# A change to a kernel

A Trainium2 kernel in raw Bass. Each change is traced through the code before it is run; then its result is given, and at the end why.

## The inputs

From the reference program:

~~~python
D_MODEL = 1024
BATCH = 1
SEQ = 256
DEPTH = 2
D_FF = 2816
RWKV_HEADS = 8
RWKV_HEAD_DIM = 64
RWKV_WIDTH = RWKV_HEADS * RWKV_HEAD_DIM
RWKV_DECAY_RANK = 32
RWKV_A_RANK = 32
RWKV_GATE_RANK = 96
MLSTM_HEADS = 4
MLSTM_HEAD_DIM = 128
MLSTM_WIDTH = MLSTM_HEADS * MLSTM_HEAD_DIM
MLSTM_CONV = 4
MLSTM_CHUNK = 128
RWKV_COLS = 3 * RWKV_WIDTH + RWKV_DECAY_RANK + RWKV_A_RANK + RWKV_GATE_RANK
MLSTM_COLS = 4 * MLSTM_WIDTH + 2 * MLSTM_HEADS
GATE_COLS = 2 * D_MODEL
N_IN = RWKV_COLS + MLSTM_COLS + GATE_COLS
RMS_EPS = 1e-6
RWKV_GN_EPS = 64e-5
MLSTM_NORM_EPS = 1e-5
L2_EPS = 1e-12
kernel_name = 'hybrid_rwkv7_mlstm_macaron_adaln'
~~~

The reference program's inputs, by name, type and shape:

~~~text
x: float32 [1, 256, 1024]
c: float32 [1, 1024]
ada_w: float32 [2, 1024, 9216]
ada_b: float32 [2, 9216]
norm_g: float32 [2, 3, 1024]
ffn_w_in: float32 [2, 2, 1024, 5632]
ffn_w_out: float32 [2, 2, 2816, 1024]
mix_w_in: float32 [2, 1024, 5800]
rwkv_mu: float32 [2, 1696]
rwkv_w0: float32 [2, 512]
rwkv_w_up: float32 [2, 32, 512]
rwkv_a0: float32 [2, 512]
rwkv_a_up: float32 [2, 32, 512]
rwkv_g_up: float32 [2, 96, 512]
rwkv_k_k: float32 [2, 512]
rwkv_k_a: float32 [2, 512]
rwkv_r_k: float32 [2, 8, 64]
rwkv_ln_g: float32 [2, 512]
rwkv_ln_b: float32 [2, 512]
mlstm_conv_w: float32 [2, 4, 1024]
mlstm_conv_b: float32 [2, 1024]
mlstm_gate_b: float32 [2, 8]
mlstm_ln_g: float32 [2, 512]
branch_w_rwkv: float32 [2, 512, 1024]
branch_w_mlstm: float32 [2, 512, 1024]
mix_w_out: float32 [2, 1024, 1024]
final_g: float32 [1024]
~~~

## The kernel

This version passes the check below. Parts that the changes do not touch are left out, as marked.

~~~python
from contextlib import ExitStack
import numpy as np
import concourse.bass as bass
from concourse import mybir
F32 = mybir.dt.float32
ALU = mybir.AluOpType
ACT = mybir.ActivationFunctionType
AXX = mybir.AxisListType.X
P = 128
D = 1024
KT = D // P
T = 256
TT = T // P
DEPTH = 2
FF = 2816
NC = FF // P
PAIRS_FF = NC // 2
STEPS = PAIRS_FF + 1
RING_CELLS = 12
SLOT = 3 * D
FULLS = 8
END_BANKS = (1, 2, 3, 7)
RW = 512
NH = 4
C_WA = 3 * RW
C_G = C_WA + 64
C_Q = C_G + 96
C_K = C_Q + 512
C_V = C_K + 512
C_O = C_V + 512
C_IF = C_O + 512
C_GR = C_IF + 8
C_GM = C_GR + D
PROJ = [
    [(0, 256, 0), (512, 128, 256)],
    [(C_WA, 64, 0), (C_IF, 4, 64), (C_IF + 4, 4, 96), (C_G, 96, 128), (640, 128, 224)],
    [(768, 256, 0), (256, 128, 256)],
    [(384, 128, 0), (1024, 256, 128)],
    [(1280, 256, 0), (C_Q, 128, 256)],
    [(C_Q + 128, 384, 0)],
    [(C_K, 384, 0)],
    [(C_K + 384, 128, 0), (C_V, 256, 128)],
    [(C_V + 256, 256, 0), (C_O, 128, 256)],
    [(C_O + 128, 384, 0)],
]
WIDE = [max(at + w for _, w, at in block) for block in PROJ]
N_PROJ = len(PROJ)
U_GATES = NC + N_PROJ
U_BRANCH = U_GATES + KT
U_OUT = U_BRANCH + 4
# ... lines 51 to 57 stand in the diff
    last, places, held, had = [-1] * RING_CELLS, [], [], []
    def oldest(size, withheld):
        starts = [c for c in range(0, RING_CELLS, size) if not set(range(c, c + size)) & withheld]
        return min(starts, key=lambda c: max(last[c:c + size]))
    withheld = set()
    for u in range(DEPTH * USES):
        if u % USES == HELD_FROM:
            c = oldest(3, set())
            held.append(c)
            had.append(max(last[c:c + 3]))
            withheld = set(range(c, c + 3))
        if u % USES == HELD_TO:
            withheld = set()
        size = CELLS[u % USES]
        c = oldest(size, withheld)
        places.append((c, max(last[c:c + size])))
        last[c:c + size] = [u] * size
    return places, held, had
RING, HELD, HELD_BEFORE = ring_places()
PAIRS = (("k 1", 2, 0, (2, 0), (2, 128)), ("q 1", 0, 1, (5, 128), (5, 256)), ("mk 0", 2, 0, (6, 0), (6, 128)),
         ("mk 1", 0, 1, (6, 256), (7, 0)),
         ("gates 0", 0, 0, 0, None),
         ("gates 1", 2, 1, 1, None))
PAIR_NAMES = [pair[0] for pair in PAIRS]
def pair_before(label, buffers):
    i, at = PAIR_NAMES.index(label), 2 if buffers else 1
    return next((PAIR_NAMES[n] for n in reversed(range(i)) if PAIRS[n][at] == PAIRS[i][at]), None)
def pair_uses(label):
    _, _, _, top, bottom = PAIRS[PAIR_NAMES.index(label)]
    return [U_GATES + top] if bottom is None else [NC + b for b in sorted({top[0], bottom[0]})]
GATE_PLACES = (("num", 5), ("n", 8), ("a", 8), ("b", 8), ("c", 8), ("d", 8), ("e", 8), ("f", 9), ("h", 7),
               ("i", 4), ("j", 5), ("k", 5), ("tail", 13))
GATE_BANK = (2, 3, 6, 7, 6, 7, 6, 7)
def gate_steps(place):
    first = 32
    for name, n in GATE_PLACES:
        if name == place:
            return range(first, first + n)
        first += n
BLOCK = 512
WIDE_BLOCK = 1024
UNITS = 4
def ada_blocks(l, half):
    if half == 0:
        return [(l, 2 * D + n * WIDE_BLOCK) for n in range(2 if l else 0, 6)]
    return [(l, 8 * D)] + [(l + 1, n * WIDE_BLOCK) for n in range(4) if l + 1 < DEPTH]
ROW_TILES = 6
SUMS_BEFORE = {}
for _l in range(DEPTH):
    for _half in range(2):
        for _p in range(1, PAIRS_FF):
            SUMS_BEFORE[_l, _half, "up", _p] = len(SUMS_BEFORE)
        for _p in range(PAIRS_FF):
            SUMS_BEFORE[_l, _half, "down", _p] = len(SUMS_BEFORE)
T_BATCHES = ((0, 3), (3, 7), (7, 10), (10, 11))
ADA_BEFORE = {}
for _l in range(DEPTH):
    for _half in range(2):
        ADA_BEFORE[_l, _half] = sum(len(ada_blocks(l, h)) for l in range(DEPTH) for h in range(2)
                                    if (l, h) < (_l, _half))
ADA_PLACES = [("up", s, 1.0 if s == 1 else 1.9) for s in range(1, STEPS - 2)] + \
    [("down", p, 0.6 if p in (0, 3) else 1.1) for p in range(8)]
def units_at(l, half, kind, i):
    n, total = UNITS * len(ada_blocks(l, half)), sum(w for _, _, w in ADA_PLACES)
    before, done = 0.0, []
    for k, j, w in ADA_PLACES:
        if (k, j) == (kind, i):
            done = [int(n * b / total + 0.5) for b in (before, before + w)]
        before += w
    return range(*done) if done else range(0)
DECAY = float(np.exp(-0.5))
RMS_EPS = 1e-6
GN_EPS = 64e-5
ML_EPS = 1e-5
L2_EPS = 1e-12
NEG = -1e30
R_ADA, R_NORM, ROWS_A = 0, 72, 96
RB_MU, RB_MUWA, RB_MUG, RB_W0, RB_A0, RB_KK, RB_KA, RB_RK, RB_LNG, RB_LNB = 0, 12, 13, 14, 18, 22, 26, 30, 34, 38
RB_CW, RB_CB, RB_MLG, RB_BI, ROWS_B = 42, 74, 82, 86, 87
N_PARAM_DMAS = 20
class Steps:
    def __init__(self, name, numbers, sem):
        self.name, self.sem = name, sem
        self.known = numbers.get(name)
        self.numbers = numbers
        self.count = 0
        self.layer = None
        self.labels = {}
    def step(self, label=None, layer=None):
        self.count += 1
        if label is not None:
            key = (self.layer if layer is None else layer, label)
            assert key not in self.labels, key
            self.labels[key] = self.count
        return self.sem, 1
    def close(self):
        self.numbers[self.name] = self.labels
    def at(self, l, label):
        if self.known is None:
            return self.sem, 1
        return self.sem, self.known[(l, label)]
    def last(self, l=None):
        return self.sem, self.count
def trunk(nc, numbers, x_in, c_in, ada_w, ada_b, norm_g, ffn_w_in, ffn_w_out, mix_w_in, rwkv_mu, rwkv_w0,
          rwkv_w_up, rwkv_a0, rwkv_a_up, rwkv_g_up, rwkv_k_k, rwkv_k_a, rwkv_r_k, rwkv_ln_g, rwkv_ln_b,
          conv_w, conv_b, gate_b, mlstm_ln_g, branch_r, branch_m, w_out, final_g, out):
    with ExitStack() as ctx:
        def sb(name, shape):
            return ctx.enter_context(nc.sbuf_tensor(name, shape, F32))
        def sem(name):
            return ctx.enter_context(nc.semaphore(name))
        def view(flat, *shape):
            names = "abcd"[:len(shape)]
            return flat.rearrange("p (" + " ".join(names) + ") -> p " + " ".join(names),
                                  **dict(zip(names, shape)))
# ... lines 173 to 222 left out
        t_sums = view(y_both[:, :, :].rearrange("p a b -> p (a b)"), 4, 4, P)
        def carve(*shape):
            size = int(np.prod(shape))
            flat = arena[:, taken[0]:taken[0] + size]
            taken[0] += size
            assert taken[0] <= 16128, taken[0]
            return view(flat, *shape)
        w_sums = carve(2, 4, 4, 2 * P)
        hidT = carve(NC, T)
        t_first = carve(3, 4, P)
        t_last = carve(4, P)
        parts = [raw[:, 4 * q:4 * q + 4, 1:T + 1] for q in range(2)]
        sil = raw[:, 8:12, 1:T + 1]
        out_parts = raw[:, 0:8, 1:P + 1]
        d_sums = view(arena[:, 4096:8192], 2, 4, 4, P)
        t_hid = [t_first[:, p] for p in range(3)] + [t_sums[:, n] for n in range(4)] + \
            [t_first[:, p] for p in range(3)] + [t_last]
        y_r, y_m = y_both[:, 0:4, :], y_both[:, 4:8, :]
        def group_set(flat):
            return (view(flat[:, 0:1024], 2, TT, 2, P), view(flat[:, 1024:1536], 2, T),
                    view(flat[:, 1536:2048], 2, T), view(flat[:, 2048:3072], 2, 2, T))
        taken[0] = 0
        set_0 = carve(3072)
        v_tm = carve(4, TT, P)
        b_tm = carve(4, TT, P)
        region = taken[0]
        k_tm = carve(4, TT, P)
        az = carve(16, P)
        chain = taken[0]
        taken[0] = region
        layer_sets = [[group_set(set_0), group_set(ring[:, 1024 * held:1024 * held + SLOT])] for held in HELD]
        conv_in = carve(8, T + 3)
        qk_flat = carve(8 * T)
        rows_m = carve(6, T)
        wk = carve(4, P)
        c_aug = carve(NH, 129)
        q_in = carve(4, P)
        prep = taken[0]
        v_aug = carve(TT, NH, 129)
        sig_o = carve(4, T)
        e_t = carve(8, P)
        qk = view(qk_flat, 8, T)
        taken[0] = prep
        sw, cum, aa, kk, kp, d_neg = (carve(2, T) for n in range(6))
        taken[0] = chain
        mrb = carve(16, 64)
        o64 = carve(16, 32)
        mk = carve(16, P)
        xf = carve(16, 64)
        small = taken[0]
        px = carve(2, 16, 32)
        pt, xt, o32 = (carve(16, 32) for n in range(3))
        taken[0] = small
        uz = carve(16, P)
        h_s = carve(12, 64)
        qt = view(set_0[:, 1024:2048], 8, P)
        gt_s = view(set_0[:, 2048:2560], 8, 64)
        s_s = view(set_0[:, 2560:3072], 8, 64)
        diag = view(o64.rearrange("p a b -> p (a b)"), 8, 64)
        y_squares = view(mrb.rearrange("p a b -> p (a b)"), 2, 8, 64)
        ada_first = view(arena[:, 2048:2048 + 6 * 4 * BLOCK], 6, 4, BLOCK)
        out_sums = view(arena[:, 6144:6144 + 3 * 2048], 3, 4, 4, P)
        merged_sums = view(arena[:, 3072:5120], 4, 4, P)
        final_diag = view(raw[:, :, :].rearrange("p a b -> p (a b)")[:, 0:D], KT, P)
        scaled = view(arena[:, 0:KT * (T + 1)], KT, T + 1)
        quarters = view(xn[:, :, :].rearrange("p a b -> p (a b)"), 2, 4, 2, P)
        in_sums = view(ada_stage[:, :, :, :].rearrange("p a b c -> p (a b c)"), 2, 4, 4, P)
        in_t_sums = view(arena[:, 3072:5120], 4, 4, P)
        in_parts = view(xn[:, 1, 0:5 * P], 5, P)
        gate_parts = view(xn[:, 0, 0:4 * P], 4, P)
        shift_tmp = view(xn[:, 0, 0:512], 2, T)
        y_tmp = layer_sets[0][0][2]
        branch_gates = view(ada_stage[:, :, :, :].rearrange("p a b c -> p (a b c)"), KT, 2, T)
        merged = view(xn[:, :, :].rearrange("p a b -> p (a b)"), KT, T)
        yn_r = xn[:, :, 0:512]
        yn_m = xn[:, :, 512:1024]
        ps = ctx.enter_context(nc.psum_tensor("ps", [P, 8, 512], F32))
        def quad(b):
            return view(ps[:, b, :], 4, P)
        def duo(b):
            return view(ps[:, b, :], 2, T)
        slot_full = [sem(f"slot_full{s}") for s in range(FULLS)]
        slot_free = sem("slot_free")
        ada_full = [sem(f"ada_full{s}") for s in range(2)]
        first_full = [sem(f"first_full{s}") for s in range(6)]
        half_full = sem("half_full")
        ada_done = sem("ada_done")
        c_full = sem("c_full")
        x_full = sem("x_full")
        g_full = sem("g_full")
        params_full = sem("params_full")
        stored = sem("stored")
        gu_ready = sem("gu_ready")
        sil_ready = sem("sil_ready")
        hid_ready = sem("hid_ready")
        w_summed = sem("w_summed")
        t_summed = sem("t_summed")
        h_summed = sem("h_summed")
        x_products = sem("x_products")
        z_products = sem("z_products")
        x_copied = sem("x_copied")
        z_copied = sem("z_copied")
        parts_ready = sem("parts_ready")
        PE = Steps("pe_done", numbers, sem("pe_done"))
        DV = Steps("dve_done", numbers, sem("dve_done"))
        AC = Steps("act_done", numbers, sem("act_done"))
        PO = Steps("pool_done", numbers, sem("pool_done"))
        def slot(l, use, size=SLOT):
            at = 1024 * RING[l * USES + use][0]
            return ring[:, at:at + size]
        def full_of(l, use):
            return slot_full[(l * USES + use) % FULLS]
        def t_sums_done(l, name):
            return 4 * (1 + [(None, "start"), (0, "mixer"), (0, "half 1"), (1, "mixer")].index((l, name)))
        def landed(l, use):
            u = l * USES + use
            return full_of(l, use), 16 * sum(FILL[n % USES] for n in range(u % FULLS, u + 1, FULLS))
        def tile_weights(l, place):
            b, at = place
            return view(slot(l, NC + b, 8 * WIDE[b]), 8, WIDE[b])[:, :, at:at + P]
        def pair_weights(l, label):
            _, _, _, top, bottom = PAIRS[PAIR_NAMES.index(label)]
            if bottom is None:
                w = view(slot(l, U_GATES + top, 2048), 2, 8, P)
                return w[:, 0], w[:, 1]
            return tile_weights(l, top), tile_weights(l, bottom)
        def parts_of(label):
            if label == "gates 0":
                return gate_parts, gate_parts[:, 3, :]
            if label == "gates 1":
                return in_parts, in_parts[:, 3, :]
            return in_parts, in_parts[:, 3 + PAIR_NAMES.index(label) % 2, :]
        def up_use(half, p):
            return half * (NC + N_MIX) + p
        def down_use(half, p):
            return half * (NC + N_MIX) + PAIRS_FF + p
        def up_banks(p):
            return (0, 1, 2) if p % 2 else (4, 5, 6)
        def pairs_before(l, half, p):
            return (2 * l + half) * (PAIRS_FF - 1) + p - 1
        def up_weights(l, half, p):
            return view(slot(l, up_use(half, p), 4096), 8, 2, 2 * P)
        def down_weights(l, half, p):
            return view(slot(l, down_use(half, p), 2048), 2, 2, 4, P)
        def steps_before(l, half):
            return (2 * l + half) * STEPS
        def first_rows(col, n):
            return ada_w[0, n * 512:n * 512 + 512, col:col + BLOCK].rearrange("(k p) n -> p k n", p=P)
        def unit_rows(l, col, n):
            return ada_w[l, n * 256:n * 256 + 256, col:col + WIDE_BLOCK].rearrange("(k p) n -> p k n", p=P)
        def wide_stage(v):
            return view(ada_stage[:, v % 2].rearrange("p a b -> p (a b)"), 2, WIDE_BLOCK)
        def t_hid_done(l, half, p):
            batch = next(n for n, (_, end) in enumerate(T_BATCHES) if p < end)
            return 4 * ((2 * l + half) * len(T_BATCHES) + batch + 1)
        block = ctx.enter_context(nc.Block())
        @block.sync
        def _(sp):
            waited = [0]
            def room(l, use):
                u, before = l * USES + use, RING[l * USES + use][1]
                if before >= 0:
                    sp.wait_ge(slot_free, before + 1)
                waited[0] = max(waited[0], before + 1)
                assert u < FULLS or waited[0] >= u - FULLS + 1, u
            def ffn(l, half):
                win = ffn_w_in[l:l + 1, half, :, :].rearrange("a (k p) (g n) -> p (a k) g n", p=P, g=2)
                for p in range(PAIRS_FF):
                    use, col = up_use(half, p), 2 * P * p
                    room(l, use)
                    rows = slice(KT // 2 if l == half == p == 0 else 0, KT)
                    for g in range(2):
                        sp.dma_start(up_weights(l, half, p)[:, rows, g, :], win[:, rows, g, col:col + 2 * P])\
                          .then_inc(full_of(l, use), 16)
                for p in range(PAIRS_FF):
                    use, row = down_use(half, p), 2 * P * p
                    room(l, use)
                    sp.dma_start(view(slot(l, use, 2048), 2, D),
                                 ffn_w_out[l:l + 1, half, row:row + 2 * P, :].rearrange("a (c p) n -> p (a c) n", p=P))\
                      .then_inc(full_of(l, use), 16)
            sp.dma_start(rows_c[:, :], c_in.rearrange("a (k p) -> (a k) p", p=P)).then_inc(c_full, 16)
            sp.dma_start(xn[:, :, :], x_in.rearrange("b (t p) d -> p (b t) d", p=P)).then_inc(x_full, 16)
            for u in (4, 5, 2, 3, 6, 7):
                sp.dma_start(ada_first[:, u - 2], first_rows(u // 2 * BLOCK, u % 2))\
                  .then_inc(first_full[u - 2], 16)
                if u == 5:
                    win = ffn_w_in[0:1, 0, :, :].rearrange("a (k p) (g n) -> p (a k) g n", p=P, g=2)
                    for g in range(2):
                        sp.dma_start(up_weights(0, 0, 0)[:, 0:KT // 2, g, :], win[:, 0:KT // 2, g, 0:2 * P])\
                          .then_inc(half_full, 16)
            for l in range(DEPTH):
                ll = bass.ds(l, 1)
                ffn(l, 0)
                win = mix_w_in[ll, :, :].rearrange("a (k p) n -> p (a k) n", p=P)
                for b, pieces in enumerate(PROJ):
                    use = NC + b
                    room(l, use)
                    dst = view(slot(l, use, 8 * WIDE[b]), 8, WIDE[b])
# ... lines 421 to 441 stand in the diff
                    sp.dma_start(view(slot(l, use, 2048), 8, 256),
                                 w_out[ll, :, n * 256:n * 256 + 256].rearrange("a (k p) n -> p (a k) n", p=P))\
                      .then_inc(full_of(l, use), 16)
                ffn(l, 1)
            for t in range(TT):
                for n in range(2):
                    sp.wait_ge(*(AC if n else DV).at("end", f"out {t} {n}"))
                    sp.dma_start(out[0, t * P:t * P + P, n * 512:n * 512 + 512], xn[:, t, n * 512:n * 512 + 512])\
                      .then_inc(stored, 16)
            sp.wait_ge(stored, TT * 2 * 16)
        @block.gpsimd
        def _(po):
            def fill(tile, value, label=None):
                if PO.last(None)[1]:
                    po.wait_ge(*PO.last(None))
                po.memset(tile, value).then_inc(*PO.step(label))
            def keep(tile, op, base, pattern, cm, other, label=None):
                po.wait_ge(*PO.last(None))
                po.affine_select(out=tile, in_=tile, compare_op=op, fill=other, base=base,
                                 pattern=pattern, channel_multiplier=cm).then_inc(*PO.step(label))
            for u in range(2):
                po.dma_start(ada_stage[:, u], first_rows(0, u)).then_inc(ada_full[u], 16)
            fill(ident[:, :], 0.0)
            keep(ident[:, :], ALU.not_equal, 0, [[-1, P]], 1, 1.0, "ident")
            fill(ones[:, :], 1.0, "ones")
            for n, value in enumerate((RMS_EPS, GN_EPS, ML_EPS, float(np.log(2.0 ** 8)))):
                fill(eps[:, n:n + 1], value, "eps" if n == 3 else None)
            fill(spread[:, :], 0.0)
            for q in range(4):
                keep(spread[:, :], ALU.not_equal, -32 * q, [[-1, 32]], 1, 1.0, "spread" if q == 3 else None)
            fill(rows_b[:, :], 0.0, "rows_b")
            fill(cols_m[:, :], 0.0)
            fill(raw[:, :, 0:1], 0.0)
            fill(raw_wa[:, 0:1], 0.0)
            fill(raw_g[:, 0:1], 0.0)
            fill(reset[:, :], 1.0)
            keep(view(reset[:, :], 4, 64), ALU.is_gt, 0, [[0, 4], [1, 64]], 0, 0.0)
            fill(headsum[:, :], 1.0)
            keep(headsum[:, 64:128], ALU.is_ge, -64, [[0, 64]], 1, 0.0)
            keep(headsum[:, 0:64], ALU.is_ge, 63, [[0, 64]], -1, 0.0)
            fill(ident2[:, :], 0.0)
            keep(ident2[:, :], ALU.not_equal, 0, [[-1, 64]], 1, 1.0)
            keep(ident2[:, :], ALU.not_equal, -64, [[-1, 64]], 1, 1.0)
            po.wait_ge(*PO.last(None))
            po.tensor_tensor(view(quarters_of[:, :], NH, 32), ident[:, 64:68].unsqueeze(2).broadcast_to([P, NH, 32]),
                             ident[:, 96:100].unsqueeze(2).broadcast_to([P, NH, 32]), ALU.add).then_inc(*PO.step())
            fill(neg_mask[:, :], 0.0)
            keep(neg_mask[:, :], ALU.is_ge, 0, [[1, P]], -1, NEG)
            def diagonal_blocks(tile, size):
                v = view(tile, P // size, size)
                keep(v, ALU.is_ge, 0, [[-size, P // size], [0, size]], 1, 0.0)
                keep(v, ALU.is_ge, size - 1, [[size, P // size], [0, size]], -1, 0.0)
            def of_chunks(tile):
                for c in range(2):
                    po.wait_ge(*PO.last(None))
                    rows = slice(64 * c, 64 * c + 64)
                    po.tensor_copy(tile[rows, :], full[rows, rows]).then_inc(*PO.step())
            def of_blocks(tile):
                for r in range(4):
                    po.wait_ge(*PO.last(None))
                    rows = slice(32 * r, 32 * r + 32)
                    po.tensor_copy(tile[rows, :], full[rows, rows]).then_inc(*PO.step())
            full = y_r[:, 0, 0:P]
            for n, first in enumerate((0, 1, 0)):
                fill(full, 1.0)
                keep(full, ALU.is_ge, -first, [[1, P]], -1, 0.0)
                diagonal_blocks(full, 64)
                of_chunks(mask_t[:, n, :])
            for n, size in enumerate((16, 32)):
                fill(full, 1.0)
                keep(full, ALU.is_ge, -1, [[-1, P]], 1, 0.0)
                diagonal_blocks(full, size)
                of_blocks(mask_n[:, n, :])
            po.wait_ge(*PO.last(None))
            po.tensor_tensor(mask_n[:, 1, :], mask_n[:, 1, :], mask_n[:, 0, :], ALU.subtract)\
              .then_inc(*PO.step("constants"))
            for l in range(DEPTH):
                for half in range(2):
                    if half:
                        po.wait_ge(*PE.at(l, "num"))
                        po.memset(xf[32:64, :, 0:32], 0.0).then_inc(*PO.step())
                        po.memset(xf[96:128, :, 0:32], 0.0).then_inc(*PO.step(f"xf {l}"))
                    for n, (layer, col) in enumerate(ada_blocks(l, half)):
                        for h in range(UNITS):
                            v = ADA_BEFORE[l, half] * UNITS + n * UNITS + h
                            po.wait_ge(ada_done, 4 * (v + 1) if v < 2 else 16 + 2 * (v - 1))
                            if v == 0:
                                po.wait_ge(*landed(0, up_use(0, 1)))
                            if half and n == 0:
                                po.wait_ge(*DV.at(l, "merge 3"))
                            po.dma_start(wide_stage(v), unit_rows(layer, col, h)).then_inc(ada_full[v % 2], 16)
            PO.close()
        @block.scalar
        def _(ac):
# ... lines 536 to 559 left out
            def ffn(l, half, before):
                nc.scalar.preload_act_table(ACT.Silu)
                for s in range(STEPS):
# ... lines 563 to 570 left out
                    if s == 0 and before[1] != "start":
# ... lines 572 to 574 left out
                        continue
                    if s == 1 and before[1] != "start":
# ... lines 577 to 579 left out
                        continue
                    if s < 2:
                        ac.wait_ge(gu_ready, n + 1)
                        nc.scalar.activation(sil[:, s, :], ps[:, 4 + s, 0:256], ACT.Silu).then_inc(sil_ready, 1)
                        continue
                    i, (bank_x, _, bank_z), part = pairs_before(l, half, p), up_banks(p), parts[p % 2]
                    ac.wait_ge(x_products, 3 * i + 1)
                    nc.scalar.activation(part[:, 0, :], ps[:, bank_x, 0:256], ACT.Copy).then_inc(x_copied, 1)
# ... lines 588 to 590 left out
                    nc.scalar.activation(part[:, 1, :], ps[:, bank_x, 0:256], ACT.Copy).then_inc(x_copied, 1)
                    ac.wait_ge(z_products, 2 * i + 1)
                    nc.scalar.activation(part[:, 2, :], ps[:, bank_z, 0:256], ACT.Copy).then_inc(z_copied, 1)
                    ac.wait_ge(x_products, 3 * i + 3)
                    nc.scalar.activation(part[:, 3, :], ps[:, bank_x, 0:256], ACT.Copy).then_inc(x_copied, 1)
# ... lines 596 to 601 left out
            def params_of(l, first=0, end=N_PARAM_DMAS):
                def rows(src):
                    return src.rearrange("a (r p) -> (a r) p", p=P)
                ll = slice(l, l + 1)
                params = (
                    (rows_a[R_ADA:R_ADA + 72, :], rows(ada_b[ll, :])),
                    (rows_a[R_NORM:R_NORM + 24, :], norm_g[ll, :, :].rearrange("a n (r p) -> (a n r) p", p=P)),
                    (rows_b[RB_MU:RB_MU + 12, :], rows(rwkv_mu[ll, 0:C_WA])),
                    (rows_b[RB_MUWA:RB_MUWA + 1, 0:64], rwkv_mu[ll, C_WA:C_G]),
                    (rows_b[RB_MUG:RB_MUG + 1, 0:96], rwkv_mu[ll, C_G:C_Q]),
                    (rows_b[RB_W0:RB_W0 + 4, :], rows(rwkv_w0[ll, :])),
                    (rows_b[RB_A0:RB_A0 + 4, :], rows(rwkv_a0[ll, :])),
                    (rows_b[RB_KK:RB_KK + 4, :], rows(rwkv_k_k[ll, :])),
                    (rows_b[RB_KA:RB_KA + 4, :], rows(rwkv_k_a[ll, :])),
                    (rows_b[RB_RK:RB_RK + 4, :], rwkv_r_k[ll, :, :].rearrange("a (r h) n -> (a r) (h n)", h=2)),
                    (rows_b[RB_LNG:RB_LNG + 4, :], rows(rwkv_ln_g[ll, :])),
                    (rows_b[RB_LNB:RB_LNB + 4, :], rows(rwkv_ln_b[ll, :])),
                    (rows_b[RB_CW:RB_CW + 32, :], conv_w[ll, :, :].rearrange("a w (r p) -> (a w r) p", p=P)),
                    (rows_b[RB_CB:RB_CB + 8, :], rows(conv_b[ll, :])),
                    (rows_b[RB_MLG:RB_MLG + 4, :], rows(mlstm_ln_g[ll, :])),
                    (rows_b[RB_BI:RB_BI + 1, 64:68], gate_b[ll, 0:4]),
                    (rows_b[RB_BI:RB_BI + 1, 96:100], gate_b[ll, 4:8]),
                    (up_wa[0:32, :], rwkv_w_up[ll, :, :].rearrange("a r n -> (a r) n")),
                    (up_wa[32:64, :], rwkv_a_up[ll, :, :].rearrange("a r n -> (a r) n")),
                    (up_g[:, :], rwkv_g_up[ll, :, :].rearrange("a r n -> (a r) n")),
# ... lines 627 to 645 left out
            for l in range(DEPTH):
# ... lines 647 to 664 left out
                def gates(place):
                    for s in gate_steps(place):
                        if s % 16 == 15:
                            ct = s // 16
                            ac.wait_ge(*PE.at(l, f"gates {ct}"))
                            act(branch_gates[:, ct], duo(GATE_BANK[ct]), ACT.Sigmoid, f"gates {ct}")
                def sigmoids(g):
                    ac.wait_ge(*PE.at(l, f"up w {g}"))
                    ac.wait_ge(*PE.at(l, f"up {g}"))
                    for n, (dst, rows) in enumerate(((sw, RB_W0), (aa, RB_A0))):
# ... lines 675 to 752 left out
                for ct in range(2):
                    ac.wait_ge(*DV.at(l, f"gates {ct}"))
                    act(branch_gates[:, ct], branch_gates[:, ct], ACT.Sigmoid, f"gates {ct}")
# ... lines 756 to 840 left out
        def _(dv):
# ... lines 842 to 881 left out
            def modulated(l, name):
# ... lines 883 to 885 left out
                for b in range(1, 4):
                    two, k = slice(2 * b, 2 * b + 2), 2 * b + 1
# ... lines 888 to 893 left out
            def squares(l, name):
                for b in range(2):
                    two = slice(2 * b, 2 * b + 2)
# ... lines 897 to 913 left out
            def ffn_up(l, half, before):
                for s in range(STEPS):
                    n, p = steps_before(l, half) + s, s - 1
                    if s < 2:
# ... lines 918 to 938 left out
                        continue
                    dst = hidT[:, 2 * p:2 * p + 2, :]
                    i, (bank_x, bank_w, bank_z), part = pairs_before(l, half, p), up_banks(p), parts[p % 2]
                    dv.wait_ge(x_copied, 3 * i + 3)
                    dv.wait_ge(z_copied, i + 1)
                    free(V.tensor_tensor(part[:, 0, :], part[:, 0, :], ps[:, bank_w, 0:256], ALU.add))
                    free(V.tensor_tensor(part[:, 2, :], part[:, 2, :], part[:, 3, :], ALU.add))
                    dv.wait_ge(z_products, 2 * i + 2)
                    V.tensor_tensor(part[:, 1, :], part[:, 1, :], ps[:, bank_z, 0:256], ALU.add).then_inc(parts_ready, 1)
# ... lines 948 to 955 left out
                    free(V.tensor_tensor(dst[:, :, 0:P], part[:, 0, :].rearrange("p (c n) -> p c n", c=2),
                                         ps[:, bank_x, 0:256].rearrange("p (c n) -> p c n", c=2), ALU.mult))
                    V.tensor_tensor(dst[:, :, P:T], part[:, 1, :].rearrange("p (c n) -> p c n", c=2),
                                    part[:, 2, :].rearrange("p (c n) -> p c n", c=2), ALU.mult).then_inc(hid_ready, 1)
# ... lines 960 to 996 left out
            def residual(l, half, name):
# ... lines 998 to 1007 left out
                def added(k, part, t, label=None):
                    new = x[:, k, t]
                    free(V.scalar_tensor_tensor(new, part, gate_c[:, k:k + 1], new, ALU.mult, ALU.add), label)
                for k in range(4, KT):
                    added(k, quarters[:, 1, k - 4].rearrange("p t n -> p (t n)"), slice(0, T))
                dv.wait_ge(*PE.at(l, f"P2 {half}"))
                link(l, V.tensor_tensor(c11, c11, quad(4), ALU.add))
                for k in range(4):
                    added(k, quarters[:, 0, k].rearrange("p t n -> p (t n)"), slice(0, T))
                dv.wait_ge(*PE.at(l, f"sums read {half} {PAIRS_FF - 1}"))
                dv.wait_ge(*DV.last(l))
                for k in range(4):
                    added(k, quad(5)[:, k, :], slice(P, T), f"x {name} {k // 2}" if k % 2 else None)
                dv.wait_ge(*PE.at(l, f"P4 {half}"))
                for k in range(4, KT):
                    added(k, quad(6)[:, k - 4, :], slice(0, P), f"x {name} {k // 2}" if k % 2 else None)
# ... lines 1024 to 1037 left out
            def weight_sums(l, half, p, late):
# ... lines 1039 to 1044 left out
                if not late:
                    dv.wait_ge(*landed(l, up_use(half, p)))
# ... lines 1047 to 1053 left out
            def down_sums(l, half, p):
# ... lines 1055 to 1058 left out
                dv.wait_ge(*landed(l, down_use(half, p)))
# ... lines 1060 to 1114 left out
            def half_factors(n):
                some, scales = slice(4 * n, 4 * n + 4), slice(8 + 4 * n, 12 + 4 * n)
# ... lines 1117 to 1126 left out
            def first_normed(b):
                two = slice(2 * b, 2 * b + 2)
# ... lines 1129 to 1131 left out
            for u, stage, full in ((0, ada_stage[:, 0], ada_full[0]), (1, ada_stage[:, 1], ada_full[1]),
                                   (2, ada_first[:, 0], first_full[0]), (3, ada_first[:, 1], first_full[1])):
                acc = ada_acc[:, u // 2, :]
                dv.wait_ge(full, 16)
# ... lines 1136 to 1163 left out
            for l in range(DEPTH):
# ... lines 1165 to 1210 left out
                def pair_sums(label):
# ... lines 1212 to 1214 left out
                    for use in pair_uses(label):
                        dv.wait_ge(*landed(l, use))
# ... lines 1217 to 1233 left out
                def gate_rows():
                    dv.wait_ge(*AC.at(l, "ln f"))
                    link(l, V.scalar_tensor_tensor(R[:, lf, :], R[:, fp, :], 0.0, R[:, fa, :], ALU.min, ALU.subtract))
                    for c in range(2):
                        w = slice(c * P, c * P + P)
# ... lines 1239 to 1249 left out
                def prep_first(g):
                    pair = slice(2 * g, 2 * g + 2)
# ... lines 1252 to 1273 left out
                def prep_last(g):
                    ar, bt, kt, hats = sets[g]
                    pair = slice(2 * g, 2 * g + 2)
# ... lines 1277 to 1380 left out
                for ct in range(2):
                    pair(f"gates {ct}", lambda i, ct=ct: branch_gates[:, ct, i, :])
# ... lines 1383 to 1399 left out
                def flipped(label, dst, source):
                    free(V.transpose(flat(dst), flat(source)), label)
# ... lines 1402 to 1404 left out
                def power(label):
                    dv.wait_ge(*PE.at(l, label))
                    for g in (1, 0):
                        part = px[:, 1, 8 * g:8 * g + 8]
                        if not g:
                            dv.wait_ge(*AC.at(l, f"{label} 0"))
                        free(V.tensor_tensor(part, part, view(ps[:, 2 + g, :], 8, 64)[:, :, 32:64], ALU.add), f"{label} {g}")
# ... lines 1412 to 1438 left out
                for r in range(4):
                    rows, at = slice(32 * r, 32 * r + 32), 32 * (r % 2)
# ... lines 1441 to 1491 left out
                def out_weight_sums(p):
                    use = U_OUT + p
                    w = view(slot(l, use, 2048), 8, 2, P)
                    a11, a12, a21, a22 = (w[:, k:k + 4, g, :] for g in range(2) for k in (0, 4))
                    s1, s2, s3, s4 = (out_sums[:, p, n] for n in range(4))
                    dv.wait_ge(*landed(l, use))
# ... lines 1498 to 1502 left out
                for j in range(4):
                    part = branch_gates[:, 2 * j:2 * j + 2, 1, :]
                    dv.wait_ge(*AC.at(l, f"gates {2 * j + 1}"))
                    dv.wait_ge(*PE.at(l, f"branch m {j}"))
                    free(V.tensor_tensor(part, part, duo(4 + j), ALU.mult), f"branch m {j}")
                out_weight_sums(0)
                for j in range(4):
                    two = slice(2 * j, 2 * j + 2)
                    part = branch_gates[:, two, 0, :]
                    dv.wait_ge(*PE.at(l, f"branch r {j}"))
                    link(l, V.tensor_tensor(part, part, duo(4 + j), ALU.mult))
                    link(l, V.tensor_tensor(merged[:, two, :], part, branch_gates[:, two, 1, :], ALU.add), f"merge {j}")
# ... lines 1515 to 1523 left out
                for p in range(3):
# ... lines 1525 to 1535 left out
                    for i, halves in enumerate((out_parts[:, 0:7:6, :], out_parts[:, 4:6, :])):
# ... lines 1537 to 1563 left out
        def _(pe):
# ... lines 1565 to 1575 left out
            def ahead(l, name, w0, w1, w2):
                pe.wait_ge(*DV.at(l, f"factors {name}"))
                for n, w in enumerate((w0, w1, w2)):
# ... lines 1579 to 1605 left out
            def ffn(l, half, name, before):
# ... lines 1607 to 1612 left out
                def up(s):
                    w = up_weights(l, half, 0)
                    if s == 0:
                        pe.wait_ge(*landed(l, up_use(half, 0)))
# ... lines 1617 to 1628 left out
                def up_pair(p):
# ... lines 1630 to 1636 left out
                    pe.wait_ge(*landed(l, up_use(half, p)))
# ... lines 1638 to 1673 left out
                def down_product(number, p):
# ... lines 1675 to 1681 left out
                    if number == 1:
                        pe.wait_ge(*landed(l, down_use(half, p)))
# ... lines 1684 to 1770 left out
            for l in range(DEPTH):
# ... lines 1772 to 1775 left out
                def block_of(b):
                    use = NC + b
                    pe.wait_ge(*landed(l, use))
                    return view(slot(l, use, 8 * WIDE[b]), 8, WIDE[b])
                def product(out_, w, cols, tokens=None, after=False):
                    for k in range(KT):
                        if after:
                            hT_ready(l, "half 0", k)
                        if tokens is None:
                            last = mm(out_, w[:, k, cols], hT[:, k, :], start=(k == 0), stop=(k == KT - 1))
                        else:
                            last = mm(out_, hT[:, k, tokens], w[:, k, cols], start=(k == 0), stop=(k == KT - 1))
# ... lines 1788 to 1791 left out
                def tile(bank, n, w, at, rows=P, label=None, after=False):
                    last = product(ps[0:rows, bank, n * 256:n * 256 + 256], w, slice(at, at + rows), after=after)
                    if label is not None:
                        last.then_inc(*PE.step(label))
                def pair(label, begin=True, end=True):
                    _, bank, buffer, _, _ = PAIRS[PAIR_NAMES.index(label)]
                    for use in pair_uses(label):
                        pe.wait_ge(*landed(l, use))
# ... lines 1800 to 1827 left out
                def gates(place):
                    for s in gate_steps(place):
                        ct, half, k = s // 16, s // 8 % 2, s % 8
                        use = U_GATES + ct
                        if s % 16 == 0:
                            pe.wait_ge(*landed(l, use))
                            pe.wait_ge(*(AC.at(l, f"gates {ct - 2}") if ct >= 4 else
                                         DV.at(l, "num read")))
                        w = view(slot(l, use, 2048), 2, 8, P)[:, half]
                        last = mm(duo(GATE_BANK[ct])[:, half, :], w[:, k, :], hT[:, k, :], start=(k == 0),
# ... lines 1838 to 1841 left out
                        if s % 16 == 15:
                            last.then_inc(*PE.step(f"gates {ct}"))
                            owed[0] = True
                def r_up(g):
                    for q in range(2):
                        p = 2 * g + q
                        for n, rows in enumerate((slice(0, 32), slice(32, 64))):
# ... lines 1849 to 1875 left out
                for bank, rows in ((5, slice(64, 68)), (4, slice(96, 100))):
# ... lines 1877 to 1922 left out
                def values(half, at, *tiles):
                    for t in tiles:
                        last = product(ps[:, 2 + t, half * 256:half * 256 + 256], w, slice(at, at + 256),
                                       slice(t * P, t * P + P))
# ... lines 1927 to 1934 left out
                for h in range(NH):
                    rows = slice(32 * h, 32 * h + 32)
# ... lines 1937 to 1940 left out
                for n, (row, c) in enumerate(((c_, 0), (c_, 1), (en, 0), (en, 1), (wi, 0))):
# ... lines 1942 to 1985 left out
                for ct in range(2):
                    pair(f"gates {ct}")
                    owed[0] = True
                gates("num")
                chunks = [slice(64 * c, 64 * c + 64) for c in range(2)]
# ... lines 1991 to 1997 left out
                heads = [(q, t, h, slice(64 * h, 64 * h + 64)) for q in range(4) for t in range(TT) for h in range(2)]
                quarter = [slice(32 * r, 32 * r + 32) for r in range(4)]
                def home(c, h):
                    return chunks[(c + h) % 2]
                def turned(name):
                    source = {"v": lambda q, t: raw[:, 8 + q, 1 + t * P:1 + t * P + P],
                              "b": lambda q, t: sets[q // 2][3][:, 0, q % 2, t * P:t * P + P],
                              "k": lambda q, t: sets[q // 2][3][:, 1, q % 2, t * P:t * P + P]}[name]
                    for q in range(4):
                        for t in range(TT):
                            at = 64 * (2 * q + t)
                            for h, hh in enumerate(chunks):
                                last = nc.tensor.transpose(ps[:, h, at:at + 64], source(q, t)[hh], ident[hh, hh])
# ... lines 2011 to 2025 left out
                for q, t, h, hh in heads:
                    ar, bt, kt, hats = sets[q // 2]
                    at = 64 * (2 * q + t)
                    for r, rows in enumerate(quarter):
# ... lines 2030 to 2109 left out
                for n, banks in enumerate(((3, 1), (2, 0))):
# ... lines 2111 to 2127 left out
                for q in range(4):
                    for t in range(TT):
                        for n in range(2):
                            for h, hh in enumerate(chunks):
# ... lines 2132 to 2148 left out
                def chain_step(c):
                    for q in range(4):
                        for h in range(2):
                            hh = slice(64 * h, 64 * h + 64)
# ... lines 2153 to 2160 left out
                for q in range(4):
                    for t in range(TT):
                        for n in range(2):
                            for h, hh in enumerate(chunks):
# ... lines 2165 to 2193 left out
                def branch(n, j, y, label):
                    use = U_BRANCH + 2 * n + j // 2
                    if j % 2 == 0:
                        pe.wait_ge(*landed(l, use))
                    w = view(slot(l, use, 2048), 4, 512)
# ... lines 2199 to 2221 left out
                def out_pair(p):
                    w = view(slot(l, U_OUT + p, 2048), 8, 2, P)
# ... lines 2224 to 2237 left out
                for p in range(3):
                    both, a11, a12, a22, s1, s2, s3, s4 = out_pair(p)
                    pe.wait_ge(*landed(l, U_OUT + p))
# ... lines 2241 to 2264 left out
                w = view(slot(l, U_OUT + 3, 2048), 8, 256)
                pe.wait_ge(*landed(l, U_OUT + 3))
# ... lines 2267 to 2311 left out
~~~

## The check

Each version is built for the chip and then run in the instruction-level simulator with its race detector on. The run must end, and the outputs must be finite and agree with the reference within bounds. A version can fail by a data race, a semaphore race, a deadlock, NaN or inf, wrong values, a read of memory that it has not written, or a refusal by the build. The simulator fills memory that was never written with NaN and refuses most reads of bytes that still belong to an earlier tile.

## Change 1, to the kernel above

~~~diff
--- before.py
+++ after.py
@@ -51,7 +51,8 @@
 N_MIX = N_PROJ + KT + 4 + 4
 USES = NC + N_MIX + NC
 FFN_FILL, FFN_CELLS = [2] * PAIRS_FF + [1] * PAIRS_FF, [4] * PAIRS_FF + [2] * PAIRS_FF
-FILL = FFN_FILL + [len(b) for b in PROJ] + [2] * KT + [1] * 4 + [1] * 4 + FFN_FILL
+PIECES, IN_FLIGHT = 8, 3
+FILL = FFN_FILL + [len(b) for b in PROJ] + [PIECES] * KT + [PIECES] * 2 + [1] * 2 + [1] * 4 + FFN_FILL
 CELLS = FFN_CELLS + [3] * (N_PROJ + KT + 4) + [2] * 4 + FFN_CELLS
 HELD_FROM, HELD_TO = NC + 4, U_BRANCH + 2
 def ring_places():
@@ -421,21 +422,33 @@
                     for col, width, at in pieces:
                         sp.dma_start(dst[:, :, at:at + width], win[:, :, col:col + width])\
                           .then_inc(full_of(l, use), 16)
+                def paced(use, n):
+                    full, all_landed = landed(l, use)
+                    if n >= IN_FLIGHT:
+                        sp.wait_ge(full, all_landed - 16 * (PIECES - 1 - n + IN_FLIGHT))
                 for ct in range(KT):
                     use = U_GATES + ct
                     room(l, use)
-                    for n, col in enumerate((C_GR, C_GM)):
-                        sp.dma_start(view(slot(l, use, 2048), 2, 8, P)[:, n],
-                                     win[:, :, col + ct * P:col + ct * P + P]).then_inc(full_of(l, use), 16)
+                    for n in range(PIECES):
+                        col, k = (C_GR, C_GM)[n % 2] + ct * P, slice(n // 2 * 2, n // 2 * 2 + 2)
+                        paced(use, n)
+                        sp.dma_start(view(slot(l, use, 2048), 2, 8, P)[:, n % 2, k],
+                                     win[:, k, col:col + P]).then_inc(full_of(l, use), 16)
                 for n in range(4):
                     use = U_BRANCH + n
                     cols = slice(n % 2 * 512, n % 2 * 512 + 512)
                     room(l, use)
                     if use == HELD_TO:
                         sp.wait_ge(*DV.at(l, "qt"))
-                    sp.dma_start(view(slot(l, use, 2048), 4, 512),
-                                 (branch_m, branch_r)[n // 2][ll, :, cols].rearrange("a (k p) n -> p (a k) n", p=P))\
-                      .then_inc(full_of(l, use), 16)
+                    dst = view(slot(l, use, 2048), 4, 512)
+                    source = (branch_m, branch_r)[n // 2][ll, :, cols].rearrange("a (k p) n -> p (a k) n", p=P)
+                    if FILL[use] == 1:
+                        sp.dma_start(dst, source).then_inc(full_of(l, use), 16)
+                        continue
+                    for i in range(PIECES):
+                        k, part = i // 2, slice(i % 2 * 256, i % 2 * 256 + 256)
+                        paced(use, i)
+                        sp.dma_start(dst[:, k:k + 1, part], source[:, k:k + 1, part]).then_inc(full_of(l, use), 16)
                 for n in range(4):
                     use = U_OUT + n
                     room(l, use)
~~~

### Trace

1. The diff, hunk by hunk.
   - Constants: `PIECES, IN_FLIGHT = 8, 3`. `FILL` becomes 8 for the eight gate uses, 8 for the first two branch uses and 1 for the other two.
   - `paced(use, n)`: a new wait on the sync engine, on `slot_full` of that use.
   - Gates: two DMAs per use become eight, each covering two k blocks of one gate.
   - Branch: uses `U_BRANCH` and `U_BRANCH + 1` become eight DMAs, each one k block by 256 columns. The other two stay whole.
   - No PSUM bank, tile shape or ring place is altered.

2. Is `FILL` still aligned with the use numbers? `FFN_FILL` has 11 + 11 = 22 entries and `PROJ` 10. Then follow 8, 2 + 2, 4 and 22, which is 70. `USES` = 22 + (10 + 8 + 4 + 4) + 22 = 70. The gates start at 32 = `U_GATES` and the branches at 40 = `U_BRANCH`. `FILL[40]` and `FILL[41]` are 8, `FILL[42]` and `FILL[43]` are 1. In the loop `use` is below `USES`, so `FILL[use]` selects the path that matches the count.

3. Do the gate pieces cover the slot exactly?
   - n = 0: column `C_GR`, k 0:2. n = 1: `C_GM`, k 0:2.
   - n = 4: `C_GR`, k 4:6. n = 7: `C_GM`, k 6:8.
   - The destination `view(slot(l, use, 2048), 2, 8, P)[:, n % 2, k]` is [128, 2, 128], and the source `win[:, k, col:col + P]` is [128, 2, 128].
   - All 2 × 8 blocks are named once, and `(C_GR, C_GM)[n % 2] + ct * P` is the old start column. The layout matches `pair_weights` and `gates`.

4. Do the branch pieces cover theirs? For i = 0..7, k = i // 2 runs 0,0,1,1,2,2,3,3 and `part` alternates 0:256 and 256:512. Both sides are [128, 1, 256], and the four k blocks of 512 columns are complete. `use == HELD_TO` is 42, a whole use, so the wait on `qt` still precedes its only DMA. These are plain copies without cast from the sync queue, with contiguous last dims of 512 or 1024 bytes and 128 partitions, so the operands are legal.

5. Do the consumers wait for all eight pieces? `landed` sums `16 * FILL` over uses of the same residue up to u. For u = 32, layer 0, the last gate increment brings the semaphore to base + 128, and consumers such as `gates` use `pe.wait_ge(*landed(l, use))`. Full counts of all DMAs issued so far admit only one set of increments. Neither unwritten nor partly written weights reach the matmuls.

6. Could an earlier use on the same semaphore still be in flight? Use 32 shares `slot_full[0]` with use 24. `room` asserts `waited[0] >= u - FULLS + 1`, which is 25, so `slot_free` has reached at least 25. The lines that increment `slot_free` are left out. On the printed intent use 24 has been consumed, so its count has landed. The base value is settled when the first piece is issued.

7. Now the pacing values. `paced` waits for `all_landed - 16 * (PIECES - 1 - n + IN_FLIGHT)`, and `all_landed` = base + 128.
   - n = 0, 1, 2: no wait; three DMAs go out, each adding 16 to the same semaphore.
   - n = 3: base + 128 − 16 × 7 = base + 16.
   - n = 5: base + 128 − 16 × 5 = base + 48, with five issued (80 in all).
   - n = 7: base + 128 − 16 × 3 = base + 80, with seven issued (112 in all).

   Every threshold is reachable from DMAs already issued, so the sync engine does not wait on work behind itself. No deadlock arises from this wait.

8. Which increments meet the wait at n = 3? Pieces 0, 1 and 2 are outstanding, 48 possible in total, and the wait asks for 16. Is piece 0 bound to finish first because all three left the same queue? The Trainium skill's page on DMA: Bandwidth & Descriptors states that completion is not FIFO per issuing engine. It also warns that when DMAs in flight share a semaphore, a wait for one DMA's count can pass on another's engine completions. So base + 16 can be met by piece 0, by piece 1, by piece 2, or by a mix of their engines' increments. No line between the three issues and the wait orders them.

9. Does the ambiguity persist? At n = 4 the wait is base + 32 with four issued. At n = 7 it is base + 80 with seven issued. Each of the five paced waits in a use has two spare DMAs in flight that can substitute for the expected ones. This happens in 10 uses per layer, first in layer 0 at use 32.

10. Is data endangered by it? The wait only throttles issue. Piece 3 writes bytes disjoint from pieces 0 to 2, and `room` has already freed the whole slot. So no overlapping access and no wrong value follows. The ambiguity remains in the semaphore itself: an intermediate threshold on a counter that several unordered DMAs increment. The other printed waits on `slot_full` ask for the complete count through `landed`. `stored` likewise waits for `TT * 2 * 16`, the total.

11. Weighing. Slot coverage, counts, the final waits and liveness close in steps 2 to 7. The remaining fault is `sp.wait_ge(full, all_landed - 16 * (PIECES - 1 - n + IN_FLIGHT))`, which different increments can meet on the first gate use, whatever values result. The race detector checks waits of that form, so a semaphore race is forecast. A residual chance of passing remains if the detector treats DMAs of one queue as ordered.

Verdict before the run: it fails with a semaphore race (chance of passing: 24 in 100).

### Result

The version failed with a semaphore race.

~~~text
SemaphoreRace: SP (I-149) waits for semaphore $100 slot_full0 >= 128, which can be met by SP (I-145) (incremented it to 128) and also by SP (I-147) (incremented it to 160): on hardware the wait may pass after either.
~~~

## Trying a fix

Step 8 found it. On `slot_full0` base is 112, so SP's I-149 wait is 112 + 16 = 128; I-145 raises the count to 128, I-147 to 160. A repair must count every increment already issued; `paced` alone serves gates and branches, so both are mended there.

~~~diff
--- before.py
+++ after.py
@@ -425,6 +425,6 @@
                 def paced(use, n):
                     full, all_landed = landed(l, use)
-                    if n >= IN_FLIGHT:
-                        sp.wait_ge(full, all_landed - 16 * (PIECES - 1 - n + IN_FLIGHT))
+                    if n and n % IN_FLIGHT == 0:
+                        sp.wait_ge(full, all_landed - 16 * (PIECES - n))
                 for ct in range(KT):
                     use = U_GATES + ct
~~~

For use 32 the waits become 160 before piece 3 and 208 before piece 6, each the total of everything issued on `slot_full0`. Later pieces are issued behind the wait, so no other increment can meet it early. At most three pieces stay in flight, and `FILL` and `landed` are unchanged. A second fault could still lie behind the first, for instance between uses that share a semaphore, but the order through `slot_free` is as before; passing is likely. Chance of passing: 90 in 100.

The patched version passed the check.

The pass confirms that waits on the full issued total end the race, also on the branch uses; the patched version was not run on a chip. It cures the fault and keeps the pieces, but gives up the sliding window: each batch of three lands before the next starts. "At most three pieces stay in flight" holds within one use only: pieces 6 and 7 can overlap the next use's first three. "A repair must count every increment already issued" is too strict: a separate semaphore for each of the three pieces in flight would also remove the ambiguity and could keep the window.

## Why change 1 failed

The deciding rule is in the Trainium skill's page DMA: Bandwidth & Descriptors: completion is not FIFO per issuing engine, so an intermediate value of a semaphore shared by DMAs in flight is ambiguous. Before the change the printed `slot_full` waits asked for the full `landed` count.

On a chip (not run) the wait only throttles: pieces write disjoint bytes, `room` has freed the slot, and consumers await the full count. Only the checker objects.

The trace in hindsight. Step 8 decided it, and steps 7 and 9 hold with it: five paced waits in each of 10 uses per layer, each with two DMAs to spare. Steps 6 and 10, and the try's reliance on the order through `slot_free`, rest on left-out `slot_free` increments. Step 11 left open whether the detector treats DMAs of one queue as ordered; the result settles that their completions are not. Step 10's view that data stays safe follows from the code and was not run separately.

To carry over. When one DMA fill is split and paced on a shared semaphore, count the DMAs outstanding at each wait: a threshold below the sum of everything issued can be met by several of them, unless each increment that it leaves out is ordered after those that it counts. Waiting in batches for that whole sum avoids this, and so does a separate semaphore for each piece in flight.
